# A change to a kernel

A Trainium2 kernel in Tile for eight cores. Each change is traced through the code before it is run; then its result is given, and at the end why.

## The inputs

From the reference program:

~~~python
D_MODEL = 1024
BATCH = 1
SEQ = 1024
DEPTH = 1
GRID_W = 64
CTX_LEN = 256
N_BRANCH = 4
D_A = D_MODEL // 2
SC_K = 3
D_NA = D_MODEL // 2
NA_HEADS = 8
NA_HD = D_NA // NA_HEADS
NA_KH = 8
NA_KW = 16
D_HY = D_MODEL // 2
HY_EMB = 33
HY_FH = 64
HY_SHIFT = 0.05
HY_FAST = 0.3
HY_SLOW = 1.5
HY_TARGET = 1e-2
D_CF = D_MODEL // 2
CF_K = 31
D_FF = ((8 * D_MODEL + 3 * 256 - 1) // (3 * 256)) * 256
EPS = 1e-6
OFF_A = 0
OFF_Q = OFF_A + 3 * D_A
OFF_K = OFF_Q + D_NA
OFF_V = OFF_K + D_NA
OFF_HY = OFF_V + D_NA
OFF_CF = OFF_HY + 3 * D_HY
OFF_G = OFF_CF + 2 * D_CF
N_IN = OFF_G + N_BRANCH * D_MODEL
kernel_name = 'hybrid_conv_na_hyena_conformer_dit_block'
~~~

## The kernel

This version passes the check below. Parts that the changes do not touch are left out, as marked.

~~~python
import math
import ml_dtypes
import numpy as np
import concourse.bass as bass
from concourse import mybir
AX = ("core_a", "core_b", "hbm")
BF = mybir.dt.bfloat16
F32 = mybir.dt.float32
ALU = mybir.AluOpType
ACTF = mybir.ActivationFunctionType
AXL = mybir.AxisListType
EPS = 1e-6
NEG = -1.0e9
MAGIC = 12582912.0
DBG = None
def input_shard_spec():
    return {
        "conv_a": (None, None, AX),
        "conv_d": (None, None, AX),
        "conv_d_b": (None, AX),
        "hy_skip": (None, AX),
        "rpb": (None, AX, None, None),
    }
def _consts():
    b16 = ml_dtypes.bfloat16
    i = np.arange(1024)
    perm = 2 * (i % 512) + i // 512
    ang = 2.0 * np.pi * np.outer(perm, perm).astype(np.float64) / 2048.0
    cm = np.cos(ang)
    sm = np.sin(ang)
    sm[0, :] = 0.0
    sm[:, 0] = 0.0
    alt = np.where(perm % 2 == 0, 1.0, -1.0)
    s0 = sm[0:128, :].copy()
    s0[0, :] = alt
    lay = lambda m: np.ascontiguousarray(m.reshape(8, 128, 1024).transpose(1, 0, 2)).astype(b16)
    t = np.linspace(0.0, 1.0, 1024, dtype=np.float32)[:, None]
    w = 2.0 * math.pi * np.arange(1024, dtype=np.float32)[:, None] / 1024
    f = np.linspace(1e-4, 15, 16, dtype=np.float32)[None, :]
    z = np.concatenate([t, np.cos(f * w), -np.sin(f * w)], axis=-1)[perm]
    deltas = np.abs(np.linspace(math.log(1e-2) / 1.5, math.log(1e-2) / 0.3, 512, dtype=np.float32))
    win = (np.exp(-t * deltas[None, :]) + 0.05)[perm]
    win = np.ascontiguousarray(win.reshape(8, 128, 512).transpose(1, 0, 2)).astype(b16)
    col = np.arange(64)
    oh = np.zeros((32, 64, 64), np.float32)
    for a in range(64):
        lo = min(max(col[a] - 8, 0), 48)
        for b in range(64):
            if lo <= col[b] < lo + 16:
                oh[col[b] - col[a] + 15, a, b] = 1.0
            else:
                oh[31, a, b] = NEG
    i2 = np.zeros((128, 64), np.float32)
    for s in range(2):
        i2[s * 64 + np.arange(64), np.arange(64)] = 1.0
    return dict(
        cm=lay(cm), sm=lay(sm), s0=s0.astype(b16), zt=np.ascontiguousarray(z.T).astype(np.float32), win=win,
        oh=oh.reshape(32, 4096).astype(b16), i2=i2.astype(b16), ident=np.eye(128).astype(b16),
    )
I32 = mybir.dt.int32
def kernel(tc, ins, outs):
    nc = tc.nc
    out = outs[0]
    G = [list(range(8))]
    C = {k: nc.inline_tensor(v, name="cst_" + k) for k, v in _consts().items()}
    V, S, P, T, Y = nc.vector, nc.scalar, nc.gpsimd, nc.tensor, nc.sync
    pid = Y.partition_id()
    msched = tc.manual_schedule()
    msched.__enter__()
    pcm = tc.sbuf_pool(name="persist", bufs=1)
    persist = pcm.__enter__()
    psum_cm = tc.psum_pool(name="ps", bufs=1)
    psum = psum_cm.__enter__()
    slot_cm = tc.sbuf_pool(name="slots", bufs=1)
    slots = slot_cm.__enter__()
    NSLOT = 14
    def mm_tile(nm, dt=F32, shape=(128, 512)):
        return psum.tile(list(shape), dt, name=nm, tag="mm", bufs=4)
    def tp_tile(nm, shape):
        return psum.tile(list(shape), BF, name=nm, tag="mm", bufs=4)
    def sc_tile(nm):
        return psum.tile([128, 1024], F32, name=nm, tag="sc", bufs=2)
    def slot(nm, shape, dt=BF):
        return slots.tile(list(shape), dt, name=nm, tag="s8", bufs=NSLOT)
    def dump(nm, ap):
        if DBG is not None:
            d = DBG(nm, list(ap.shape), ap.dtype)
            nc.sync.dma_start(out=d, in_=ap)
    ident = persist.tile([128, 128], BF, name="ident")
    vecA = persist.tile([128, 96], F32, name="vecA")
    vecB = persist.tile([128, 64], F32, name="vecB")
    nhalf = persist.tile([128, 16], F32, name="nhalf")
    ones = persist.tile([128, 128], BF, name="ones")
    mLall = persist.tile([128, 32], F32, name="mLall")
    mLall3 = mLall[:].rearrange("p (R f) -> p R f", R=8)
    siluT = persist.tile([128, 8, 2], BF, name="siluT")
    gd = persist.tile([128, 8, 512], BF, name="gd")
    aD = persist.tile([128, 8, 64], BF, name="aD")
    hyD = persist.tile([128, 8, 64], BF, name="hyD")
    cfD = persist.tile([128, 8, 64], BF, name="cfD")
    atD = persist.tile([128, 8, 64], BF, name="atD")
    xt = persist.tile([128, 1024], BF, name="xt")
    g1b = persist.tile([128, 1024], BF, name="g1b")
    vt = persist.tile([128, 10, 64], BF, name="vt")
    qT = persist.tile([64, 8, 128], BF, name="qT")
    kT = persist.tile([64, 10, 128], BF, name="kT")
    BT = persist.tile([128, 14, 64], BF, name="BT")
    BI = persist.tile([128, 5, 128], BF, name="BI")
    asrc = persist.tile([128, 8, 64], BF, name="asrc")
    mL = persist.tile([128, 4], F32, name="mL")
    A2 = persist.tile([128, 8], F32, name="A2")
    ecm = tc.sbuf_pool(name="early", bufs=1, side="right")
    E = ecm.__enter__()
    hcm = tc.sbuf_pool(name="hyena", bufs=1)
    H = hcm.__enter__()
    def rsqrt(o, x, n, pool, nm):
        t = pool.tile([128, n], F32, name="nt_" + nm, tag="nt", bufs=2)
        y = pool.tile([128, n], F32, name="ny_" + nm, tag="ny", bufs=2)
        V.tensor_scalar(out=t[:].bitcast(I32), in0=x.bitcast(I32), scalar1=1, scalar2=None, op0=ALU.logical_shift_right)
        V.tensor_scalar(out=y[:].bitcast(I32), in0=t[:].bitcast(I32), scalar1=-1, scalar2=0x5F3759DF, op0=ALU.mult, op1=ALU.add)
        for it in range(3):
            V.tensor_tensor(out=t[:], in0=y[:], in1=y[:], op=ALU.mult)
            V.scalar_tensor_tensor(out=t[:], in0=t[:], scalar=-0.5, in1=x, op0=ALU.mult, op1=ALU.mult)
            V.scalar_tensor_tensor(out=(o if it == 2 else y[:]), in0=t[:], scalar=1.5, in1=y[:], op0=ALU.add, op1=ALU.mult)
    cur = []
    def open_2(dsts, stream):
        cm = tc.collective(replica_groups=G, shared_outs=list(dsts), sems=2, stream=stream)
        cc = cm.__enter__()
        for d, sem in reversed(list(zip(dsts, cc.sems))):
            cur.append((cm, cc, d, sem, d is dsts[-1]))
    def open_x(dst, stream):
        cm = tc.collective(replica_groups=G, shared_outs=[dst], sems=1, stream=stream)
        cc = cm.__enter__()
        cur.append((cm, cc, dst, cc.sems[0], True))
    def send_x(src, **kw):
        cm, cc, dst, sem, last = cur.pop()
        cc.remote_dma_broadcast_einops(dst, src, remote_sem=sem, **kw)
        cc.wait_inc(sem, 16, acquire=[dst])
        if last:
            cm.__exit__(None, None, None)
    AG = dict(repeat="R p f -> S p R f")
    A2A = dict(rearrange="R p S f -> S p R f")
    A2AB = dict(rearrange="R (sg p) (S n) -> S (R p) sg n", sizes=dict(p=16))
    hxs = [slot(f"hx{h}", [128, 8, 4, 128]) for h in range(2)]
    for h in range(2):
        P.memset(hxs[h][:, 0, 0, 0:1], 0.0)
    stC = E.tile([16, 128], BF, name="stC")
    stA = E.tile([72, 128], BF, name="stA")
    fw = E.tile([64, 256], BF, name="fw")
    stF = E.tile([4, 64], BF, name="stF")
    zt = E.tile([33, 128], F32, name="zt")
    stB = E.tile([46, 128], BF, name="stB")
    i2 = E.tile([128, 64], BF, name="i2")
    rT = E.tile([32, 15], BF, name="rT")
    wqkv = E.tile([128, 8, 192], BF, name="wqkv")
    xr = [slot(f"xr{h}", [128, 4, 1024]) for h in range(2)]
    xv = ins["x"][0].rearrange("(R p) d -> p R d", p=128)
    ct = slot("ct", [128, 2, 1024])
    wmE = slot("wmE", [128, 8, 256])
    Y.dma_start(out=xt[:], in_=ins["x"][0][bass.ds(pid * 128, 128), :])
    S.dma_start(out=stC[0:8, :], in_=ins["c"][0].rearrange("(a b) -> a b", b=128))
    S.dma_start(out=stC[8:16, :], in_=ins["c_ctx"][:].rearrange("(a b) -> a b", b=128))
    S.dma_start(out=ident[:], in_=C["ident"][:])
    S.dma_start(out=stA[0:48, :], in_=ins["b_mod"][0].rearrange("(a b) -> a b", b=128))
    S.dma_start(out=stA[48:56, :], in_=ins["g_norm1"][0].rearrange("(a b) -> a b", b=128))
    S.dma_start(out=stA[56:64, :], in_=ins["g_norm2"][0].rearrange("(a b) -> a b", b=128))
    for i, n in enumerate(("filt_b1", "filt_b2", "filt_b3", "filt_freq")):
        P.dma_start(out=stF[i:i + 1, :], in_=ins[n][:, :])
    P.dma_start(out=fw[0:33, 0:64], in_=ins["filt_w1"][0])
    P.dma_start(out=fw[:, 64:128], in_=ins["filt_w2"][0])
    P.dma_start(out=fw[:, 128:192], in_=ins["filt_w3"][0])
    P.memset(rT[:], 1.0)
    for h in range(2):
        Y.dma_start(out=wmE[:, 4 * h:4 * h + 4, :],
                    in_=ins["w_mod"][0][512 * h:512 * h + 512, bass.ds(pid * 256, 256)].rearrange("(k p) c -> p k c", p=128))
    Y.dma_start(out=zt[:], in_=C["zt"][:, bass.ds(pid * 128, 128)])
    for R in range(4):
        for g in range(2):
            Y.dma_start(out=xr[0][:, R, 512 * g:512 * g + 512], in_=xv[:, R, 512 * g:512 * g + 512])
    for s in range(3):
        Y.dma_start(out=wqkv[:, :, s * 64:(s + 1) * 64],
                    in_=ins["w_in"][0][:, bass.ds(pid * 64 + 1536 + 512 * s, 64)].rearrange("(k p) c -> p k c", p=128))
    for R in range(4):
        Y.dma_start(out=xr[1][:, R, :], in_=xv[:, 4 + R, :])
    Y.dma_start(out=stB[0:31, 0:64], in_=ins["conv_d"][0])
    Y.dma_start(out=stB[31:32, 0:64], in_=ins["conv_d_b"][:, :])
    Y.dma_start(out=stB[32:33, 0:64], in_=ins["hy_skip"][:, :])
    Y.dma_start(out=stB[33:36, 0:64], in_=ins["conv_a"][0])
    for r in range(2):
        Y.dma_start(out=ct[:, r, :], in_=ins["ctx"][0][128 * r:128 * r + 128, :])
    Y.dma_start(out=stB[45:46, 0:64], in_=ins["q_gain"][:, :])
    Y.dma_start(out=stB[45:46, 64:128], in_=ins["k_gain"][:, :])
    for s in range(3):
        Y.dma_start(out=stB[36 + 3 * s:39 + 3 * s, 0:64], in_=ins["conv_h"][0][:, bass.ds(pid * 64 + 512 * s, 64)])
    Y.dma_start(out=i2[:], in_=C["i2"][:])
    Y.dma_start(out=stA[64:68, :].rearrange("g (R p) -> g R p", R=8), in_=ins["ln_g"][0].rearrange("(R g p) -> g R p", g=4, p=16))
    Y.dma_start(out=stA[68:72, :].rearrange("g (R p) -> g R p", R=8), in_=ins["ln_b"][0].rearrange("(R g p) -> g R p", g=4, p=16))
    oh = slot("oh", [32, 4096])
    wsecall = slot("wsecall", [128, 8, 8, 64])
    wsec = {n: wsecall[:, i] for i, n in enumerate(("x1", "hv", "x0", "cg", "ca", "cgt", "xin", "bg"))}
    def load_sec(n, off):
        Y.dma_start(out=wsec[n], in_=ins["w_in"][0][:, bass.ds(pid * 64 + off, 64)].rearrange("(k p) c -> p k c", p=128))
    load_sec("x1", 3584)
    load_sec("hv", 4096)
    load_sec("x0", 3072)
    Y.dma_start(out=oh[:], in_=C["oh"][:])
    with nc.allow_non_contiguous_dma(reason="small"):
        Y.dma_start(out=rT[0:31, :], in_=ins["rpb"][0, 0].rearrange("a b -> b a"))
    w4 = E.tile([64, 2, 64], BF, name="w4")
    win = E.tile([128, 8, 64], BF, name="win")
    Y.dma_start(out=w4[:, 0, :], in_=ins["filt_w4"][0][:, bass.ds(pid * 64, 64)])
    Y.dma_start(out=w4[:, 1, :], in_=ins["filt_w4"][0][:, bass.ds(pid * 64 + 512, 64)])
    Y.dma_start(out=win[:], in_=C["win"][:, :, bass.ds(pid * 64, 64)])
    load_sec("cg", 5120)
    load_sec("ca", 4608)
    load_sec("cgt", 1024)
    load_sec("xin", 0)
    load_sec("bg", 512)
    wmL = slot("wmL", [128, 8, 512])
    for h in range(4):
        Y.dma_start(out=wmL[:, 2 * h:2 * h + 2, :],
                    in_=ins["w_mod"][0][256 * h:256 * h + 256, bass.ds(pid * 512 + 2048, 512)].rearrange("(k p) c -> p k c", p=128))
    wg = slot("wg", [128, 8, 512])
    for h in range(4):
        Y.dma_start(out=wg[:, 2 * h:2 * h + 2, :],
                    in_=ins["w_in"][0][256 * h:256 * h + 256, bass.ds(pid * 512 + 5632, 512)].rearrange("(k p) c -> p k c", p=128))
    Cm = [slot(f"Cm{h}", [128, 4, 1024]) for h in range(2)]
    Sm = [slot(f"Sm{h}", [128, 4, 1024]) for h in range(2)]
    S0 = H.tile([128, 1024], BF, name="S0")
    for h in range(2):
        for k in range(4):
            Y.dma_start(out=Cm[h][:, k, :], in_=C["cm"][:, 4 * h + k, :])
    for h in range(2):
        for k in range(4):
            Y.dma_start(out=Sm[h][:, k, :], in_=C["sm"][:, 4 * h + k, :])
    Y.dma_start(out=S0[:], in_=C["s0"][:])
    wo = [slot(f"wo{h}", [128, 4, 1024]) for h in range(2)]
    wb = {}
    def load_wb(n, key):
        wb[n] = slot("wb_" + n, [128, 4, 1024])
        for g in range(4):
            if n == "na":
                Y.dma_start(out=wb[n][:, g, :], in_=ins[key][0][g * 128:(g + 1) * 128, :])
            else:
                Y.dma_start(out=wb[n][:, g, :], in_=ins[key][0].rearrange("(R g p) c -> g R p c", g=4, p=16)[g])
    for h in range(2):
        for k in range(4):
            Y.dma_start(out=wo[h][:, k, :], in_=ins["w_o"][0][512 * h + 128 * k:512 * h + 128 * k + 128, :])
    load_wb("cf", "w_d_out")
    load_wb("a", "w_a_out")
    load_wb("hy", "w_h_out")
    load_wb("na", "w_na_out")
    wfi = []
    wi = ins["w_ffn_in"][0]
    for c in range(11):
        t = slot(f"wfi{c}", [128, 8, 2, 256])
        for h in range(2):
            for k in range(2):
                Y.dma_start(out=t[:, 4 * k:4 * k + 4, h, :],
                        in_=wi[512 * k:512 * k + 512, 2816 * h + 256 * c:2816 * h + 256 * c + 256].rearrange("(k p) c -> p k c", p=128))
        wfi.append(t)
    wfo = []
    for c in range(6):
        nj = 4 if c < 5 else 2
        t = slot(f"wfo{c}", [128, nj, 1024])
        for j in range(nj):
            Y.dma_start(out=t[:, j, :], in_=ins["w_ffn_out"][0][512 * c + 128 * j:512 * c + 128 * j + 128, :])
            wfo.append(t[:, j])
    mEall = E.tile([128, 8, 5], F32, name="mEall")
    open_x(mEall[:], "m")
    V.memset(nhalf[:], -0.5)
    V.memset(ones[:], 1.0)
    tC = tp_tile("tC", (128, 16))
    T.transpose(out=tC[:], in_=stC[:], identity=ident[0:16, 0:16])
    st = E.tile([128, 4], F32, name="st")
    rs = E.tile([128, 12], F32, name="rs")
    j0 = E.tile([128, 1024], BF, name="j0", tag="j2", bufs=3)
    S.activation(out=siluT[:].rearrange("p k j -> p j k"), in_=tC[:].rearrange("p (j k) -> p j k", j=2), func=ACTF.Silu)
    S.activation(out=j0[:], in_=xt[:], func=ACTF.Square, accum_out=st[:, 0:1])
    mE = E.tile([128, 5], F32, name="mE")
    V.tensor_scalar(out=mE[:, 4:5], in0=st[:, 0:1], scalar1=1.0 / 1024, scalar2=EPS, op0=ALU.mult, op1=ALU.add)
    P.tensor_tensor(out=mE[:, 4:5], in0=mE[:, 4:5], in1=nhalf[:, 0:1], op=ALU.pow)
    psm = mm_tile("psm", shape=(128, 2, 2))
    for j in range(2):
        for k in range(8):
            T.matmul(psm[:, j, :], lhsT=wmE[:, k, j * 128:(j + 1) * 128], rhs=siluT[:, k, :], start=(k == 0), stop=(k == 7))
    V.tensor_copy(out=mE[:, 0:4], in_=psm[:].rearrange("p a b -> p (a b)"))
    send_x(mE[:], **AG)
    h3all = E.tile([64, 8, 128], BF, name="h3all", tag="j2", bufs=3)
    open_x(h3all[:], "f")
    tA = tp_tile("tA", (128, 64))
    T.transpose(out=tA[:], in_=stA[0:64, :], identity=ident[0:64, 0:64])
    V.tensor_copy(out=vecA[:, 0:64], in_=tA[:])
    bmod = vecA[:, 0:48]
    gn1 = vecA[:, 48:56]
    gn2 = vecA[:, 56:64]
    fwf = E.tile([64, 192], F32, name="fwf")
    fb = E.tile([64, 4], F32, name="fb")
    tF = tp_tile("tF", (64, 4))
    T.transpose(out=tF[:], in_=stF[:], identity=ident[0:4, 0:4])
    V.tensor_copy(out=fb[:], in_=tF[:])
    V.tensor_scalar(out=fb[:, 3:4], in0=fb[:, 3:4], scalar1=1.0 / (2 * math.pi), scalar2=None, op0=ALU.mult)
    V.tensor_copy(out=fwf[0:33, 0:64], in_=fw[0:33, 0:64])
    V.tensor_copy(out=fwf[:, 64:192], in_=fw[:, 64:192])
    h3 = E.tile([64, 128], BF, name="h3")
    fstate = [zt]
    def filt_layer(l):
        kk = 33 if l == 0 else 64
        psf = mm_tile(f"psf{l}", shape=(64, 128))
        T.matmul(psf[:], lhsT=fwf[0:kk, l * 64:(l + 1) * 64], rhs=fstate[0][0:kk, :], start=True, stop=True)
        arg = E.tile([64, 128], F32, name=f"arg{l}", tag="arg", bufs=2)
        V.tensor_scalar(out=arg[:], in0=psf[:], scalar1=fb[:, l:l + 1], scalar2=fb[:, 3:4], op0=ALU.add, op1=ALU.mult)
        rnd = E.tile([64, 128], F32, name=f"rnd{l}", tag="rnd")
        V.tensor_scalar(out=rnd[:], in0=arg[:], scalar1=MAGIC, scalar2=MAGIC, op0=ALU.add, op1=ALU.subtract)
        V.tensor_tensor(out=arg[:], in0=arg[:], in1=rnd[:], op=ALU.subtract)
        nxt = h3 if l == 2 else E.tile([64, 128], F32, name=f"h{l}", tag="hcur", bufs=2)
        S.activation(out=nxt[:], in_=arg[:], func=ACTF.Sin, scale=6.283184)
        fstate[0] = nxt
    filt_layer(0)
    dgx = H.tile([128, 10, 128], BF, name="dgx", tag="d25")
    Amod = E.tile([128, 2, 8], F32, name="Amod")
    Bmod = E.tile([128, 2, 8], F32, name="Bmod")
    mEv = E.tile([128, 16, 2], F32, name="mEv")
    V.tensor_copy(out=mEv[:].rearrange("p (R j) t -> p R (j t)", j=2), in_=mEall[:, :, 0:4])
    for t in range(2):
        V.tensor_tensor(out=Bmod[:, t, :], in0=mEv[:, 0:8, t], in1=bmod[:, 0:8], op=ALU.add)
        V.scalar_tensor_tensor(out=Amod[:, t, :], in0=mEv[:, 8:16, t], scalar=1.0, in1=bmod[:, 8:16], op0=ALU.add, op1=ALU.add)
        V.tensor_tensor(out=Amod[:, t, :], in0=Amod[:, t, :], in1=gn1, op=ALU.mult)
    def diag(R):
        sc_ = mEall[:, R, 4:5] if R < 8 else rs[:, R:R + 1]
        V.tensor_scalar(out=dgx[:, R, :], in0=ident[:], scalar1=sc_, scalar2=None, op0=ALU.mult)
    def affine(i, o, src, t, k):
        if i % 2 == 0:
            S.activation(out=o, in_=src, func=ACTF.Identity, scale=Amod[:, t, k:k + 1], bias=Bmod[:, t, k:k + 1])
        else:
            V.tensor_scalar(out=o, in0=src, scalar1=Amod[:, t, k:k + 1], scalar2=Bmod[:, t, k:k + 1], op0=ALU.mult, op1=ALU.add)
    def x_transpose(h, k):
        ps = mm_tile(f"xT{h}{k}", shape=(128, 4, 128))
        for r in range(4):
            T.matmul(ps[:, r, :], lhsT=xr[h][:, r, 128 * k:128 * k + 128], rhs=dgx[:, 4 * h + r, :], start=True, stop=True)
        affine(k, hxs[h][:, k], ps[:], 0, k)
    qkv_ps = {}
    def qkv(b):
        ps = sc_tile(f"psq{b}")
        for i in range(2):
            for r in range(2):
                R = 2 * i + r
                for k in range(8):
                    T.matmul(ps[:, 512 * i + 192 * r:512 * i + 192 * r + 192], lhsT=hxs[b][:, k, R, :], rhs=wqkv[:, k, :], start=(k == 0), stop=(k == 7))
        qkv_ps[b] = [(ps[:, 512 * i:512 * i + 384].rearrange("p (r c) -> p r c", r=2), 2) for i in range(2)]
    for R in range(8):
# ... lines 352 to 363 left out
    def norm_a(b):
        pss = qkv_ps[b]
        ss = E.tile([128, 12], F32, name=f"ss{b}", tag="ss", bufs=2)
        n = sum(2 * nh for _, nh in pss)
        for i, (ps, nh) in enumerate(pss):
            sq = E.tile([128, 2, 128], F32, name=f"sq{b}{i}", tag="sq", bufs=2)
            S.activation(out=sq[:, :, 0:64 * nh], in_=ps[:, :, 0:64 * nh], func=ACTF.Square)
            V.tensor_reduce(out=ss[:, 4 * i:4 * i + 2 * nh].rearrange("p (a h) -> p a h", h=nh),
                            in_=sq[:, :, 0:64 * nh].rearrange("p a (h d) -> p a h d", d=64), axis=AXL.X, op=ALU.add)
            S.copy(out=vt[:, 4 * b + 2 * i:4 * b + 2 * i + 2, :], in_=ps[:, :, 64 * nh:64 * nh + 64])
        V.tensor_scalar(out=ss[:, 0:n], in0=ss[:, 0:n], scalar1=1.0 / 64, scalar2=EPS, op0=ALU.mult, op1=ALU.add)
        rq = E.tile([128, 12], F32, name=f"rq{b}", tag="rq", bufs=2)
        P.tensor_tensor(out=rq[:, 0:n], in0=ss[:, 0:n], in1=nhalf[:, 0:n], op=ALU.pow)
        return rq
    def norm_b(b, rq):
        qns = []
        for i, (ps, nh) in enumerate(qkv_ps[b]):
            qn = E.tile([128, 2, 128], BF, name=f"qn{b}{i}", tag="qn", bufs=3)
            V.tensor_tensor(out=qn[:, :, 0:64 * nh].rearrange("p a (h d) -> p a h d", d=64),
                            in0=ps[:, :, 0:64 * nh].rearrange("p a (h d) -> p a h d", d=64),
                            in1=rq[:, 4 * i:4 * i + 2 * nh].rearrange("p (a h) -> p a h", h=nh).unsqueeze(3).to_broadcast([128, 2, nh, 64]), op=ALU.mult)
            qns.append((qn, nh))
        return qns
    def norm_T(b, qns):
        for i, (qn, nh) in enumerate(qns):
            tq = tp_tile(f"tq{b}{i}", (64 * nh, 2, 128))
            for r in range(2):
                T.transpose(out=tq[:, r, :], in_=qn[:, r, 0:64 * nh], identity=ident[:])
            o = slice(4 * b + 2 * i, 4 * b + 2 * i + 2)
            if nh == 2:
                V.tensor_scalar(out=qT[:, o, :], in0=tq[0:64], scalar1=vecB[0:64, 45:46], scalar2=None, op0=ALU.mult)
                S.activation(out=kT[:, o, :], in_=tq[64:128], func=ACTF.Identity, scale=vecB[64:128, 45:46])
            else:
                o = slice(8, 10)
                V.tensor_scalar(out=kT[:, o, :], in0=tq[:], scalar1=kg0[:], scalar2=None, op0=ALU.mult)
    def hxp(h, k, s):
        return hxs[h][:, k].rearrange("p R (n s) -> p s R n", s=2)[:, s]
    def k1(nm, n=512):
        return H.tile([128, n], BF, name=nm, tag="k1", bufs=9)
    def section(n):
        ps = mm_tile("ps_" + n)
        for h in range(2):
            for k in range(8):
                for s in range(2):
                    T.matmul(ps[64 * s:64 * s + 64, 256 * h:256 * h + 256], lhsT=wsec[n][:, k, :], rhs=hxp(h, k, s),
                             start=(k == 0), stop=(k == 7))
        return ps
    def conv(nm, Wt, nt, src):
        ps = mm_tile("cv_" + nm)
        for j in range(nt):
            T.matmul(ps[:], lhsT=Wt[:, j].rearrange("p a b -> p (a b)"), rhs=src[:, j:j + 512], start=(j == 0), stop=(j == nt - 1))
        return ps
    def pad_tile(nm, pad):
        t = E.tile([128, 512 + 2 * pad], BF, name=nm, tag=f"pad{pad}", bufs=(3 if pad == 1 else 1))
        V.memset(t[:, 0:pad], 0.0)
        V.memset(t[:, 512 + pad:512 + 2 * pad], 0.0)
        return t
    j1 = E.tile([128, 1024], BF, name="j1", tag="j2", bufs=3)
    S.activation(out=j1[:], in_=ct[:, 0, :], func=ACTF.Square, accum_out=st[:, 1:2])
    j2 = E.tile([128, 1024], BF, name="j2", tag="j2", bufs=3)
    V.scalar_tensor_tensor(out=j2[:], in0=ct[:, 1, :], scalar=1.0, in1=ct[:, 1, :], op0=ALU.mult, op1=ALU.mult, accum_out=st[:, 2:3])
    V.tensor_scalar(out=rs[:, 8:10], in0=st[:, 1:3], scalar1=1.0 / 1024, scalar2=EPS, op0=ALU.mult, op1=ALU.add)
    P.tensor_tensor(out=rs[:, 8:10], in0=rs[:, 8:10], in1=nhalf[:, 0:2], op=ALU.pow)
    qkv(1)
    rq0 = norm_a(0)
    for R in (8, 9):
        diag(R)
    hc = H.tile([128, 8, 256], BF, name="hc", tag="c4")
    for k in range(0, 8, 2):
        ps = mm_tile(f"cT{k}", shape=(128, 2, 2, 128))
# ... lines 434 to 442 left out
    P.tensor_copy(out=stB[0:45, 64:128], in_=stB[0:45, 0:64])
    tB = tp_tile("tB", (128, 46))
    T.transpose(out=tB[:], in_=stB[:], identity=ident[0:46, 0:46])
    tL = tp_tile("tL", (128, 8))
    T.transpose(out=tL[:], in_=stA[64:72, :], identity=ident[64:72, 64:72])
    cpad = E.tile([128, 34 + 4 * 6], BF, name="cpad")
    Wd = E.tile([128, 17, 2, 64], BF, name="Wd")
    W3 = E.tile([128, 4, 3, 2, 64], BF, name="W3")
    P.memset(cpad[:], 0.0)
    V.tensor_copy(out=vecB[:, 0:46], in_=tB[:])
# ... lines 453 to 459 left out
        V.tensor_scalar(out=cpad[sl, 2 - s:2 - s + 31], in0=vecB[sl, 0:31], scalar1=0.5, scalar2=None, op0=ALU.mult)
# ... lines 461 to 465 left out
    V.tensor_copy(out=vecA[:, 64:72], in_=tL[:])
    V.tensor_scalar(out=vecB[0:64, 45:46], in0=vecB[0:64, 45:46], scalar1=0.125, scalar2=None, op0=ALU.mult)
    kg0 = E.tile([64, 1], F32, name="kg0")
    S.copy(out=kg0[:], in_=vecB[64:128, 45:46])
    eh = {n: pad_tile("eh_" + n, 1) for n in ("x1", "hv", "x0")}
    psx1 = section("x1")
    S.copy(out=eh["x1"][:, 1:513], in_=psx1[:])
# ... lines 473 to 480 left out
    V.tensor_copy(out=eh["hv"][:, 1:513], in_=pshv[:])
    for phi in range(2):
        P.tensor_tensor(out=Wd[:, :, phi, :], in0=i2[:].unsqueeze(1).to_broadcast([128, 17, 64]),
                        in1=cpad[:, 1 - phi:1 - phi + 33:2].unsqueeze(2).to_broadcast([128, 17, 64]), op=ALU.mult)
    for phi in range(2):
        b0 = 34 + 1 - phi
        P.tensor_tensor(out=W3[:, 0, :, phi, :], in0=i2[:].unsqueeze(1).to_broadcast([128, 3, 64]),
                        in1=cpad[:, b0:b0 + 5:2].unsqueeze(2).to_broadcast([128, 3, 64]), op=ALU.mult)
    psx0 = section("x0")
    S.copy(out=eh["x0"][:, 1:513], in_=psx0[:])
    q1n = norm_b(1, rq1)
    Tb = persist.tile([15, 4096], BF, name="Tb", tag="gs")
# ... lines 493 to 499 left out
    Td = nc.dram_tensor("bias_scratch", [15, 4096], BF)
    P.dma_start(out=Td[:], in_=Tb[:])
    for r in range(2):
        P.dma_start(out=BT[64 * r:64 * r + 64, :, :], in_=Td[1 - r:15 - r, :].rearrange("d (c e) -> c d e", c=64))
    norm_T(1, q1n)
    pc = conv("x1", W3[:, 2], 3, eh["x1"])
    x1s = k1("x1s")
    S.copy(out=x1s[:], in_=pc[:])
    pc = conv("hv", W3[:, 3], 3, eh["hv"])
    u = k1("u")
    V.tensor_tensor(out=u[:], in0=pc[:], in1=x1s[:], op=ALU.mult)
# ... lines 511 to 513 left out
    S.activation(out=thc[:], in_=pscg[:], func=ACTF.Tanh, scale=0.5)
    tu = tp_tile("tu", (128, 4, 128))
    for b in range(4):
        T.transpose(out=tu[:, b, :], in_=u[:, b * 128:(b + 1) * 128], identity=ident[:])
    uT = H.tile([128, 4, 2, 64], BF, name="uT")
    V.tensor_copy(out=uT[:].rearrange("p a b c -> p a (b c)"), in_=tu[:])
    psca = section("ca")
    V.scalar_tensor_tensor(out=ed[:, 8:520], in0=thc[:], scalar=1.0, in1=psca[:], op0=ALU.add, op1=ALU.mult)
    pc = conv("x0", W3[:, 1], 3, eh["x0"])
    x0s = k1("x0s")
    S.copy(out=x0s[:], in_=pc[:])
# ... lines 525 to 528 left out
    kpm = H.tile([128, 2, 8, 64], BF, name="kpm", tag="d25")
    tks = []
    for i, nm in ((0, "f"), (1, "b")):
# ... lines 532 to 534 left out
        tk = E.tile([128, 8, 64], F32, name="tk" + nm, tag="j2", bufs=3)
        V.tensor_tensor(out=tk[:], in0=psk[:], in1=win[:], op=ALU.mult)
# ... lines 537 to 539 left out
    V.tensor_tensor(out=kpm[:, 0], in0=tkf[:], in1=tk[:], op=ALU.add)
    V.tensor_tensor(out=kpm[:, 1], in0=tkf[:], in1=tk[:], op=ALU.subtract)
    dump("kpm", kpm[:])
    mones = H.tile([128, 1], BF, name="mones")
# ... lines 544 to 546 left out
    S.activation(out=cfo[:], in_=psd[:], func=ACTF.Identity, bias=vecB[:, 31:32])
# ... lines 548 to 551 left out
    ps = section("cgt")
    cgs = k1("cgs")
    S.copy(out=cgs[:], in_=ps[:])
    ps = section("xin")
    V.tensor_tensor(out=ea[:, 1:513], in0=ps[:], in1=cgs[:], op=ALU.mult)
    ps = section("bg")
    bgs = k1("bgs")
    S.copy(out=bgs[:], in_=ps[:])
    ps = conv("a", W3[:, 0], 3, ea)
    ao = k1("ao")
    V.tensor_tensor(out=ao[:], in0=ps[:], in1=bgs[:], op=ALU.mult)
# ... lines 563 to 569 left out
    V.tensor_copy(out=mL[:], in_=psl[:])
    send_x(mL[:], **AG)
    open_x(gd[:], "g")
    gsrc = persist.tile([128, 8, 4, 128], BF, name="gsrc", tag="gs")
    def gate(i):
        h, blk = i // 4, i % 4
        ps = mm_tile(f"psg{i}", shape=(128, 4, 128))
        for k in range(8):
            T.matmul(ps[:], lhsT=wg[:, k, 128 * blk:128 * blk + 128], rhs=hxs[h][:, k], start=(k == 0), stop=(k == 7))
        S.activation(out=gsrc[:, 4 * h:4 * h + 4, blk, :], in_=ps[:], func=ACTF.Tanh, scale=0.5)
# ... lines 580 to 583 left out
    def dft(M, rhs, nm):
        ps = mm_tile("dft" + nm, shape=(128, 8, 64))
        for ft in range(8):
            for kt in range(8):
                T.matmul(ps[:, ft, :], lhsT=M[kt // 4][:, kt % 4, ft * 128:(ft + 1) * 128], rhs=rhs(kt), start=(kt == 0), stop=(kt == 7))
        return ps
    def nyq(rhs, nm):
        ps = mm_tile("ny" + nm, shape=(1, 64))
        for kt in range(8):
            T.matmul(ps[:], lhsT=(ones[:, 0:1] if kt < 4 else mones[:]), rhs=rhs(kt), start=(kt == 0), stop=(kt == 7))
        return ps
# ... lines 595 to 597 left out
    KAB = H.tile([128, 2, 8, 64], F32, name="KAB", tag="c4")
    KA, KB = KAB[:, 0], KAB[:, 1]
    KN = H.tile([1, 64], F32, name="KN")
    qn0 = H.tile([1, 64], BF, name="qn0")
# ... lines 602 to 642 left out
    V.tensor_copy(out=BI[:].rearrange("p a b -> p (a b)"), in_=BT[:, 2:12, :].rearrange("p a b -> p (a b)"))
# ... lines 644 to 650 left out
    def scores(pr):
        inner = 2 <= pr <= 5
        t0 = pr - 2 if inner else (0 if pr < 2 else 4)
        nt = 5 if inner else 4
        W = nt * 128 + 256
        sc = sc_tile(f"sc{pr}")
        q = qT[:, pr, :]
        if inner:
            b1, b2 = BIf[:, 0:512], BIf[:, 512:640]
        else:
            d0 = (t0 - pr + 3) * 128
            b1 = BTf[:, d0:d0 + 512]
        T.matmul(sc[:, 0:512], lhsT=q, rhs=kTf[:, t0 * 128:t0 * 128 + 512], start=True, stop=False)
        T.matmul(sc[:, 0:512], lhsT=ident[:], rhs=b1, start=False, stop=True)
        if inner:
            T.matmul(sc[:, 512:640], lhsT=q, rhs=kTf[:, (t0 + 4) * 128:(t0 + 5) * 128], start=True, stop=False)
            T.matmul(sc[:, 512:640], lhsT=ident[:], rhs=b2, start=False, stop=True)
        T.matmul(sc[:, nt * 128:nt * 128 + 256], lhsT=q, rhs=kTf[:, 1024:1280], start=True, stop=True)
        nmx = persist.tile([128, 1], F32, name=f"nmx{pr}", tag="nmx", bufs=3)
        V.tensor_reduce(out=nmx[:], in_=sc[:, 0:W], axis=AXL.X, op=ALU.max, negate=True)
        pe = persist.tile([128, 896], BF, name=f"pe{pr}", tag="pe", bufs=2)
        sm = persist.tile([128, 1], F32, name=f"sm{pr}", tag="smx", bufs=3)
        S.activation(out=pe[:, 0:W], in_=sc[:, 0:W], func=ACTF.Exp, bias=nmx[:], accum_out=sm[:])
        att[pr] = (t0, nt, pe, sm)
    def probs_T(pr):
        t0, nt, pe, sm = att[pr]
        rsm = persist.tile([128, 1], F32, name=f"rsm{pr}", tag="rsm", bufs=3)
        V.reciprocal(out=rsm[:], in_=sm[:])
        n1 = 4
        tpa = tp_tile(f"tpa{pr}", (128, 4, 128))
        for j in range(n1):
            T.transpose(out=tpa[:, j, :], in_=pe[:, j * 128:(j + 1) * 128], identity=ident[:])
        tpb = tp_tile(f"tpb{pr}", (128, 3, 128))
        for j in range(n1, nt + 2):
            T.transpose(out=tpb[:, j - n1, :], in_=pe[:, j * 128:(j + 1) * 128], identity=ident[:])
        pT = persist.tile([128, 7, 128], BF, name=f"pT{pr}", tag="pT", bufs=2)
        S.copy(out=pT[:, 0:n1, :], in_=tpa[:])
        V.tensor_copy(out=pT[:, n1:nt + 2, :], in_=tpb[:, 0:nt + 2 - n1, :])
        att[pr] = (t0, nt, pT, rsm)
    def values(pr):
        t0, nt, pT, rsm = att[pr]
        po = mm_tile(f"po{pr}", shape=(128, 64))
        for j in range(nt + 2):
            vi = t0 + j if j < nt else 8 + j - nt
            T.matmul(po[:], lhsT=pT[:, j, :], rhs=vt[:, vi, :], start=(j == 0), stop=(j == nt + 1))
        V.tensor_scalar(out=asrc[:, pr, :], in0=po[:], scalar1=rsm[:], scalar2=None, op0=ALU.mult)
    def gate_diag(nm, vec, eng, sc_=None):
        dgs = []
        for h in range(2):
            dg = persist.tile([128, 4, 128], BF, name=f"dg_{nm}{h}", tag="dg", bufs=2)
            if sc_ is None:
                eng.tensor_tensor(out=dg[:], in0=ident[:].unsqueeze(1).to_broadcast([128, 4, 128]),
                                  in1=vec[:, 4 * h:4 * h + 4].unsqueeze(2).to_broadcast([128, 4, 128]), op=ALU.mult)
            else:
                for k in range(4):
                    eng.tensor_scalar(out=dg[:, k, :], in0=ident[:], scalar1=vec[:, 4 * h + k:4 * h + k + 1], scalar2=sc_, op0=ALU.mult, op1=ALU.mult)
            dgs.append(dg)
        return dgs
    def gate_mm(gb, dgs):
        for h in range(2):
            psb = mm_tile(f"psb_{gb.name}{h}", shape=(128, 4, 128))
            T.matmul(psb[:], lhsT=ones[:], rhs=dgs[h][:], start=True, stop=True)
            S.copy(out=gb[:, 512 * h:512 * h + 512], in_=psb[:].rearrange("p a b -> p (a b)"))
    def ml_rows(i):
        if i == 0:
            V.tensor_tensor(out=mLall[:], in0=mLall[:], in1=bmod[:, 16:48], op=ALU.add)
            V.scalar_tensor_tensor(out=A2[:], in0=mLall[:, 16:24], scalar=1.0, in1=gn2, op0=ALU.add, op1=ALU.mult)
            gate_mm(g1b, gate_diag("g1", mLall[:, 0:8], V, 0.5))
            hold["a2"] = gate_diag("a2", A2, P)
# ... lines 720 to 724 left out
        if i == 2:
            gate_mm(g2b, hold["g2"])
            V.tensor_copy(out=b2c[:], in_=mLall[:, 8:16])
            tb2 = tp_tile("tb2", (8, 128))
            T.transpose(out=tb2[:], in_=b2c[:], identity=ident[:])
            S.copy(out=b2r[:], in_=tb2[:])
            V.tensor_copy(out=sel[:], in_=ident[0:8, 0:8].unsqueeze(2).to_broadcast([8, 8, 128]))
        if i == 3:
            S.copy(out=cft[:], in_=cfD[:].rearrange("p (s g) n -> p g s n", s=2))
            tc1 = tp_tile("tc1", (128, 4, 128))
            for g in range(4):
                T.transpose(out=tc1[:, g, :], in_=cft[:, g].rearrange("p a b -> p (a b)"), identity=ident[:])
            V.bn_stats(out=bns[:], in_=tc1[:].rearrange("p a b -> p (a b)"))
            S.copy(out=cn[:], in_=tc1[:].rearrange("p a b -> p (a b)"))
            V.bn_aggr(out=mv[:], in_=bns[:])
        if i == 4:
            V.tensor_scalar(out=mv[:, 1:2], in0=mv[:, 1:2], scalar1=EPS, scalar2=None, op0=ALU.add)
            rsqrt(rv[:], mv[:, 1:2], 1, B, "rv")
            V.tensor_scalar(out=cn[:], in0=cn[:], scalar1=mv[:, 0:1], scalar2=rv[:], op0=ALU.subtract, op1=ALU.mult)
    ecm.__exit__(None, None, None)
    bcm = tc.sbuf_pool(name="tail", bufs=1, side="right", reuse_waits="tile")
    B = bcm.__enter__()
    g2b = B.tile([128, 1024], BF, name="g2b")
    a2b = B.tile([128, 1024], BF, name="a2b")
    b2c = B.tile([128, 8], BF, name="b2c")
    b2r = B.tile([8, 128], BF, name="b2r")
    sel = B.tile([8, 8, 128], BF, name="sel")
    cft = B.tile([128, 4, 2, 64], BF, name="cft")
    lcf = B.tile([128, 4, 128], BF, name="lcf")
    lna = B.tile([128, 4, 128], BF, name="lna")
    cn = B.tile([128, 512], BF, name="cn")
    bns = B.tile([128, 6], F32, name="bns")
    mv = B.tile([128, 2], F32, name="mv")
    rv = B.tile([128, 1], F32, name="rv")
    WQ = (352, 320, 224, 128)
    ogs = B.tile([128, 8, 1024], BF, name="ogs")
    mT = B.tile([128, 8, 128], BF, name="mT")
    prod = [B.tile([128, 512], BF, name=f"prod{i}") for i in range(2)]
    def conf_norm():
        tc2 = tp_tile("tc2", (128, 4, 128))
        for g in range(4):
            T.transpose(out=tc2[:, g, :], in_=cn[:, g * 128:(g + 1) * 128], identity=ident[:])
        for g in range(4):
            S.activation(out=lcf[:, g, :], in_=tc2[:, g, :], func=ACTF.Silu, scale=vecA[:, 64 + g:65 + g], bias=vecA[:, 68 + g:69 + g])
    scores(0)
    for pr in range(6):
        scores(pr + 1)
        if pr < 5:
            hyena(pr)
            probs_T(pr)
            if pr > 0:
                values(pr - 1)
            ml_rows(pr)
    probs_T(5)
    values(4)
    hyena(5)
    scores(7)
    values(5)
    probs_T(6)
    hcm.__exit__(None, None, None)
    bcm2 = tc.sbuf_pool(name="tail2", bufs=1, reuse_waits="tile")
    B2 = bcm2.__enter__()
    rhs_of = {
        "cf": lambda g: lcf[:, g, :].rearrange("p (s n) -> p n s", s=2),
        "hy": lambda g: hyD[:].rearrange("p (s g) n -> p g n s", s=2)[:, g],
        "a": lambda g: aD[:].rearrange("p (s g) n -> p g n s", s=2)[:, g],
        "na": lambda g: lna[:, g, :],
    }
    mTf = mT[:].rearrange("p a b -> p (a b)")
    started = set()
    def merge(n, h):
        bi = dict(a=0, na=1, hy=2, cf=3)[n]
        ps = mm_tile(f"pb{n}{h}", shape=(128, 4, 128))
        for blk in range(4):
            for g in range(4):
                T.matmul(ps[:, blk, :], lhsT=wb[n][:, g, 512 * h + 128 * blk:512 * h + 128 * blk + 128], rhs=rhs_of[n](g),
                         start=(g == 0), stop=(g == 3))
        psf_ = ps[:].rearrange("p a b -> p (a b)")
        gsl = gd[:, 2 * bi + h, :]
        mh = mTf[:, 512 * h:512 * h + 512]
        if h not in started:
            started.add(h)
            V.scalar_tensor_tensor(out=mh, in0=gsl, scalar=1.0, in1=psf_, op0=ALU.add, op1=ALU.mult)
        else:
            pr_ = prod[h]
            V.scalar_tensor_tensor(out=pr_[:], in0=gsl, scalar=1.0, in1=psf_, op0=ALU.add, op1=ALU.mult)
            V.tensor_tensor(out=mh, in0=mh, in1=pr_[:], op=ALU.add)
    merge("a", 0)
    values(6)
    merge("a", 1)
    probs_T(7)
    values(7)
    send_x(asrc[:], **A2A)
    conf_norm()
    x1p = [sc_tile(f"x1p{h}") for h in range(2)]
    for h in range(2):
        T.matmul(x1p[h][:, 0:512], lhsT=ident[:], rhs=xt[:, 512 * h:512 * h + 512], start=True, stop=False)
    for h in range(2):
        merge("hy", h)
    for h in range(2):
        merge("cf", h)
    ta = tp_tile("ta", (128, 4, 128))
    atf = atD[:].rearrange("p a b -> p (a b)")
    for g in range(4):
        T.transpose(out=ta[:, g, :], in_=atf[:, g * 128:(g + 1) * 128], identity=ident[:])
    S.copy(out=lna[:], in_=ta[:])
    for h in range(2):
        merge("na", h)
    dump("mT", mT[:])
    for kh in range(2):
        for h in range(2):
            hs = slice(512 * h, 512 * h + 512)
            for k in range(4 * kh, 4 * kh + 4):
                T.matmul(x1p[h][:, 0:512], lhsT=mT[:, k, :], rhs=wo[k // 4][:, k % 4, hs], start=False, stop=(k == 7))
    x1b = B2.tile([128, 1024], BF, name="x1b")
    ss2 = B2.tile([128, 2], F32, name="ss2")
    h2 = B2.tile([128, 8, 128], BF, name="h2")
    jk = B2.tile([128, 512], BF, name="jk")
    rs2 = B2.tile([128, 1], F32, name="rs2")
    S.activation(out=jk[:], in_=x1p[0][:, 0:512], func=ACTF.Square, accum_out=ss2[:, 0:1])
    V.tensor_tensor(out=x1b[:, 0:512], in0=x1p[0][:, 0:512], in1=a2b[:, 0:512], op=ALU.mult)
    V.tensor_scalar(out=rs2[:], in0=ss2[:, 0:1], scalar1=1.0 / 1024, scalar2=EPS, op0=ALU.mult, op1=ALU.add)
    S.activation(out=jk[:], in_=x1p[1][:, 0:512], func=ACTF.Square, accum_out=ss2[:, 1:2])
    V.scalar_tensor_tensor(out=rs2[:], in0=ss2[:, 1:2], scalar=1.0 / 1024, in1=rs2[:], op0=ALU.mult, op1=ALU.add)
    P.tensor_tensor(out=rs2[:], in0=rs2[:], in1=nhalf[:, 0:1], op=ALU.pow)
    V.tensor_tensor(out=x1b[:, 512:1024], in0=x1p[1][:, 0:512], in1=a2b[:, 512:1024], op=ALU.mult)
    dg2 = B2.tile([128, 128], BF, name="dg2")
    V.tensor_scalar(out=dg2[:], in0=ident[:], scalar1=rs2[:], scalar2=None, op0=ALU.mult)
    ths = [mm_tile(f"th{q}", shape=(128, 4, 128)) for q in range(2)]
    for q in range(2):
        T.matmul(ths[q][:], lhsT=b2r[:], rhs=sel[:, 4 * q:4 * q + 4, :], start=True, stop=False)
    for q in range(2):
        for k in range(4):
            c0 = 128 * (4 * q + k)
            T.matmul(ths[q][:, k, :], lhsT=x1b[:, c0:c0 + 128], rhs=dg2[:], start=False, stop=(k == 3))
    S.copy(out=h2[:, 0:4, :], in_=ths[0][:])
    V.tensor_copy(out=h2[:, 4:8, :], in_=ths[1][:])
    aT = B2.tile([128, 22, 128], BF, name="aT")
    for c in range(11):
        ps = mm_tile(f"pf{c}", shape=(128, 4, 128))
        for j in range(4):
            for k in range(8):
                T.matmul(ps[:, j, :], lhsT=wfi[c][:, k, j // 2, 128 * (j % 2):128 * (j % 2) + 128], rhs=h2[:, k, :], start=(k == 0), stop=(k == 7))
        sa = B2.tile([128, 2, 128], BF, name=f"sa{c}", tag="sa", bufs=2)
        S.activation(out=sa[:], in_=ps[:, 0:2], func=ACTF.Silu)
        V.tensor_tensor(out=aT[:, 2 * c:2 * c + 2, :], in0=ps[:, 2:4], in1=sa[:], op=ALU.mult)
    ov = out[0].rearrange("(R p) d -> p R d", p=128)
    co = tc.collective(replica_groups=G, shared_outs=[ogs[:]], sems=4, stream="o")
    cc = co.__enter__()
    q0 = 0
    for q, QW in enumerate(WQ):
        qs = slice(q0, q0 + QW)
        q0 += QW
        ps = mm_tile(f"pz{q}", shape=(128, QW))
        for j in range(22):
            T.matmul(ps[:], lhsT=aT[:, j, :], rhs=wfo[j][:, qs], start=(j == 0), stop=(j == 21))
        ot = B2.tile([128, 352], F32, name=f"ot{q}", tag="ot", bufs=2)
        V.tensor_tensor(out=ot[:, 0:QW], in0=ps[:], in1=g2b[:, qs], op=ALU.mult)
        ob = B2.tile([128, QW], BF, name=f"ob{q}")
        for h in range(2):
            a, b = max(qs.start, 512 * h), min(qs.stop, 512 * h + 512)
            if a < b:
                V.tensor_tensor(out=ob[:, a - qs.start:b - qs.start], in0=ot[:, a - qs.start:b - qs.start],
                                in1=x1p[h][:, a - 512 * h:b - 512 * h], op=ALU.add)
        cc.remote_dma_broadcast_einops(ogs[:, :, qs], ob[:], remote_sem=cc.sems[q], repeat="R p f -> S p R f")
        cc.wait_inc(cc.sems[q], 16, acquire=[ogs[:, :, qs]])
        Y.dma_start(out=ov[:, 0:4, qs], in_=ogs[:, 0:4, qs])
        S.dma_start(out=ov[:, 4:8, qs], in_=ogs[:, 4:8, qs])
    co.__exit__(None, None, None)
    for cm in (bcm2, bcm, slot_cm, psum_cm, pcm):
        cm.__exit__(None, None, None)
    msched.__exit__(None, None, None)
~~~

## The check

Each version is built for the chip and then run in the instruction-level simulator with its race detector on. The run must end, and the outputs must be finite and agree with the reference within bounds. A version can fail by a data race, a semaphore race, a deadlock, NaN or inf, wrong values, a read of memory that it has not written, or a refusal by the build. The simulator fills memory that was never written with NaN and refuses most reads of bytes that still belong to an earlier tile. Tile gives a tile its slot at its first write; tiles of one tag take their slots in the order in which the code first writes them, while other ready work may be reordered; a deadlock over slots is found when the kernel is built. The race detector takes semaphore waits and drains, with what follows from them, as order. Queue order serves between TensorE's matmuls and transposes, except in the row-tile case below; on another engine it does not order a compute instruction's write after an earlier compute instruction's read, whatever the distance. It also counts as data races, when nothing orders them, two engines on one PSUM bank and 32-partition quadrant, reads included; two matmuls from different row tiles of one tiling mode into one bank and quadrant; and two Pool instructions in which different Q7 cores both read or both write the same 16 partitions, the cores being counted from each operand's start partition. A wait on an engine's compute instruction covers its earlier compute instructions. Most reads of SBUF or PSUM bytes last written under another tensor's name are refused, padding included.

## Change 1, to the kernel above

~~~diff
--- before.py
+++ after.py
@@ -3,6 +3,7 @@
 import numpy as np
 import concourse.bass as bass
 from concourse import mybir
+from concourse.replica_groups import PhysicalAddress, get_dma_mask_from_physical, logical_to_physical_core_id
 AX = ("core_a", "core_b", "hbm")
 BF = mybir.dt.bfloat16
 F32 = mybir.dt.float32
@@ -13,6 +14,11 @@
 NEG = -1.0e9
 MAGIC = 12582912.0
 DBG = None
+def _rank(arm, r):
+    phys = logical_to_physical_core_id(arm.logical - arm.logical % 8 + r, arm.node_id_4)
+    pa = PhysicalAddress.from_phys(phys, node_id=arm.node_id_4)
+    mask = get_dma_mask_from_physical(arm.pa.phys, phys)
+    return dict(pid=pa.pnc, routing_id=pa.rid, dma_engine_mask=mask), mask.bit_count()
 def input_shard_spec():
     return {
         "conv_a": (None, None, AX),
@@ -250,22 +256,26 @@
     load_wb("a", "w_a_out")
     load_wb("hy", "w_h_out")
     load_wb("na", "w_na_out")
+    par = pid % 2
     wfi = []
     wi = ins["w_ffn_in"][0]
-    for c in range(11):
-        t = slot(f"wfi{c}", [128, 8, 2, 256])
-        for h in range(2):
-            for k in range(2):
+    for c in range(6):
+        nw = 256 if c < 5 else 128
+        t = slot(f"wfi{c}", [128, 8, 2, nw])
+        for k in range(2):
+            for h in range(2):
                 Y.dma_start(out=t[:, 4 * k:4 * k + 4, h, :],
-                        in_=wi[512 * k:512 * k + 512, 2816 * h + 256 * c:2816 * h + 256 * c + 256].rearrange("(k p) c -> p k c", p=128))
-        wfi.append(t)
+                            in_=wi[512 * k:512 * k + 512, bass.ds(par * 1408 + 2816 * h + 256 * c, nw)].rearrange("(k p) c -> p k c", p=128))
+        for e in range(nw // 128):
+            wfi.append(t[:, :, :, 128 * e:128 * e + 128])
     wfo = []
-    for c in range(6):
-        nj = 4 if c < 5 else 2
+    for c in range(3):
+        nj = 4 if c < 2 else 3
         t = slot(f"wfo{c}", [128, nj, 1024])
         for j in range(nj):
-            Y.dma_start(out=t[:, j, :], in_=ins["w_ffn_out"][0][512 * c + 128 * j:512 * c + 128 * j + 128, :])
-            wfo.append(t[:, j])
+            Y.dma_start(out=t[:, j, :], in_=ins["w_ffn_out"][0][bass.ds(par * 1408 + 512 * c + 128 * j, 128), :])
+            wfo.append(t[:, j, :])
+    ogs = [slot(f"ogs{h}", [128, 8, 512]) for h in range(2)]
     mEall = E.tile([128, 8, 5], F32, name="mEall")
     open_x(mEall[:], "m")
     V.memset(nhalf[:], -0.5)
@@ -756,8 +766,8 @@
     bns = B.tile([128, 6], F32, name="bns")
     mv = B.tile([128, 2], F32, name="mv")
     rv = B.tile([128, 1], F32, name="rv")
-    WQ = (352, 320, 224, 128)
-    ogs = B.tile([128, 8, 1024], BF, name="ogs")
+    rp = B.tile([128, 2, 512], BF, name="rp")
+    h2i = B.tile([128, 8, 128], BF, name="h2i")
     mT = B.tile([128, 8, 128], BF, name="mT")
     prod = [B.tile([128, 512], BF, name=f"prod{i}") for i in range(2)]
     def conf_norm():
@@ -815,6 +825,22 @@
     probs_T(7)
     values(7)
     send_x(asrc[:], **A2A)
+    co = tc.collective(replica_groups=G, shared_outs=[h2i[:], rp[:], ogs[0][:], ogs[1][:]], sems=6, stream="o")
+    cc = co.__enter__()
+    def to_peer(dst, src, sem):
+        for arm in tc.SwitchCoreId([mybir.EngineType.Pool], n=256):
+            to, n = _rank(arm, arm.logical % 8 ^ 1)
+            cc.remote_dma(dst, src, remote_sem=cc.sems[sem], **to)
+            cc.wait_inc(cc.sems[sem], n, acquire=[dst])
+    def to_first(dst_of, src, sem, col):
+        for arm in tc.SwitchCoreId([mybir.EngineType.Pool, mybir.EngineType.SP, mybir.EngineType.Activation], n=256):
+            me = arm.logical % 8
+            to, _ = _rank(arm, 0)
+            cc.remote_dma(dst_of(me), src, remote_sem=cc.sems[sem], **to)
+            if me == 0:
+                cc.wait_inc(cc.sems[sem], sum(_rank(arm, r)[1] for r in range(8)), acquire=[dst_of(slice(0, 8))])
+                Y.dma_start(out=ov[:, 0:4, col], in_=dst_of(slice(0, 4)))
+                S.dma_start(out=ov[:, 4:8, col], in_=dst_of(slice(4, 8)))
     conf_norm()
     x1p = [sc_tile(f"x1p{h}") for h in range(2)]
     for h in range(2):
@@ -836,9 +862,13 @@
             hs = slice(512 * h, 512 * h + 512)
             for k in range(4 * kh, 4 * kh + 4):
                 T.matmul(x1p[h][:, 0:512], lhsT=mT[:, k, :], rhs=wo[k // 4][:, k % 4, hs], start=False, stop=(k == 7))
+    aT = B2.tile([128, 11, 2, 128], BF, name="aT")
+    h2 = B2.tile([128, 8, 2, 128], BF, name="h2")
+    h2o = B2.tile([128, 8, 128], BF, name="h2o")
+    sp = B2.tile([128, 2, 512], BF, name="sp")
+    ob = B2.tile([128, 2, 512], BF, name="ob")
     x1b = B2.tile([128, 1024], BF, name="x1b")
     ss2 = B2.tile([128, 2], F32, name="ss2")
-    h2 = B2.tile([128, 8, 128], BF, name="h2")
     jk = B2.tile([128, 512], BF, name="jk")
     rs2 = B2.tile([128, 1], F32, name="rs2")
     S.activation(out=jk[:], in_=x1p[0][:, 0:512], func=ACTF.Square, accum_out=ss2[:, 0:1])
@@ -857,39 +887,43 @@
         for k in range(4):
             c0 = 128 * (4 * q + k)
             T.matmul(ths[q][:, k, :], lhsT=x1b[:, c0:c0 + 128], rhs=dg2[:], start=False, stop=(k == 3))
-    S.copy(out=h2[:, 0:4, :], in_=ths[0][:])
-    V.tensor_copy(out=h2[:, 4:8, :], in_=ths[1][:])
-    aT = B2.tile([128, 22, 128], BF, name="aT")
+    S.copy(out=h2o[:, 0:4, :], in_=ths[0][:])
+    V.tensor_copy(out=h2o[:, 4:8, :], in_=ths[1][:])
+    to_peer(h2i[:], h2o[:], 0)
+    V.tensor_copy(out=h2[:, :, 0, :], in_=h2o[:])
+    S.copy(out=h2[:, 0:4, 1, :], in_=h2i[:, 0:4, :])
+    V.tensor_copy(out=h2[:, 4:8, 1, :], in_=h2i[:, 4:8, :])
+    for j in range(11):
+        P.tensor_tensor(out=wfo[j], in0=wfo[j], in1=g2b[:], op=ALU.mult)
+    x1s = B2.tile([128, 2, 512], F32, name="x1s")
+    for h in range(2):
+        S.copy(out=x1s[:, h, :], in_=x1p[h][:, 0:512])
     for c in range(11):
-        ps = mm_tile(f"pf{c}", shape=(128, 4, 128))
-        for j in range(4):
+        ps = mm_tile(f"pf{c}", shape=(128, 2, 2, 128))
+        for e in range(2):
             for k in range(8):
-                T.matmul(ps[:, j, :], lhsT=wfi[c][:, k, j // 2, 128 * (j % 2):128 * (j % 2) + 128], rhs=h2[:, k, :], start=(k == 0), stop=(k == 7))
+                T.matmul(ps[:, e], lhsT=wfi[c][:, k, e, :], rhs=h2[:, k], start=(k == 0), stop=(k == 7))
         sa = B2.tile([128, 2, 128], BF, name=f"sa{c}", tag="sa", bufs=2)
-        S.activation(out=sa[:], in_=ps[:, 0:2], func=ACTF.Silu)
-        V.tensor_tensor(out=aT[:, 2 * c:2 * c + 2, :], in0=ps[:, 2:4], in1=sa[:], op=ALU.mult)
+        S.activation(out=sa[:], in_=ps[:, 0], func=ACTF.Silu)
+        V.tensor_tensor(out=aT[:, c], in0=ps[:, 1], in1=sa[:], op=ALU.mult)
     ov = out[0].rearrange("(R p) d -> p R d", p=128)
-    co = tc.collective(replica_groups=G, shared_outs=[ogs[:]], sems=4, stream="o")
-    cc = co.__enter__()
-    q0 = 0
-    for q, QW in enumerate(WQ):
-        qs = slice(q0, q0 + QW)
-        q0 += QW
-        ps = mm_tile(f"pz{q}", shape=(128, QW))
-        for j in range(22):
-            T.matmul(ps[:], lhsT=aT[:, j, :], rhs=wfo[j][:, qs], start=(j == 0), stop=(j == 21))
-        ot = B2.tile([128, 352], F32, name=f"ot{q}", tag="ot", bufs=2)
-        V.tensor_tensor(out=ot[:, 0:QW], in0=ps[:], in1=g2b[:, qs], op=ALU.mult)
-        ob = B2.tile([128, QW], BF, name=f"ob{q}")
-        for h in range(2):
-            a, b = max(qs.start, 512 * h), min(qs.stop, 512 * h + 512)
-            if a < b:
-                V.tensor_tensor(out=ob[:, a - qs.start:b - qs.start], in0=ot[:, a - qs.start:b - qs.start],
-                                in1=x1p[h][:, a - 512 * h:b - 512 * h], op=ALU.add)
-        cc.remote_dma_broadcast_einops(ogs[:, :, qs], ob[:], remote_sem=cc.sems[q], repeat="R p f -> S p R f")
-        cc.wait_inc(cc.sems[q], 16, acquire=[ogs[:, :, qs]])
-        Y.dma_start(out=ov[:, 0:4, qs], in_=ogs[:, 0:4, qs])
-        S.dma_start(out=ov[:, 4:8, qs], in_=ogs[:, 4:8, qs])
+    sem = 3
+    def partial(h):
+        ps = mm_tile(f"pz{h}")
+        for j in range(11):
+            T.matmul(ps[:], lhsT=aT[:, j, 1, :], rhs=wfo[j][:, 512 * h:512 * h + 512], start=(j == 0), stop=(j == 10))
+        S.copy(out=sp[:, h, :], in_=ps[:])
+        to_peer(rp[:, h, :], sp[:, h, :], 1 + h)
+    partial(0)
+    partial(1)
+    for h, a, b in ((0, 0, 512), (1, 0, 256), (1, 256, 512)):
+        ps = mm_tile(f"po{h}{a}", shape=(128, b - a))
+        for j in range(11):
+            T.matmul(ps[:], lhsT=aT[:, j, 0, :], rhs=wfo[j][:, 512 * h + a:512 * h + b], start=(j == 0), stop=False)
+        T.matmul(ps[:], lhsT=ident[:], rhs=rp[:, h, a:b], start=False, stop=True)
+        V.tensor_tensor(out=ob[:, h, a:b], in0=x1s[:, h, a:b], in1=ps[:], op=ALU.add)
+        to_first(lambda m: ogs[h][:, m, a:b], ob[:, h, a:b], sem, slice(512 * h + a, 512 * h + b))
+        sem += 1
     co.__exit__(None, None, None)
     for cm in (bcm2, bcm, slot_cm, psum_cm, pcm):
         cm.__exit__(None, None, None)
~~~

### Trace

1. The hunks, in order.
 - Imports and `_rank`: destination core, routing id and engine mask of rank r, plus that mask's bit count.
 - Weights: `par = pid % 2`; `wfi` becomes 6 slot tiles holding 11 views, `wfo` 3 tiles holding 11 views; `ogs` moves from pool B to two tiles of tag `s8`.
 - Pool B: loses `ogs`, gains `rp` and `h2i`.
 - After `send_x(asrc[:], **A2A)`: one collective with four shared outs and 6 semaphores; helpers `to_peer` and `to_first`.
 - B2: `aT` and `h2` take a token-half axis; `h2o`, `sp`, `x1s` are new.
 - FFN: own and peer tokens through half the hidden width; Pool scales `wfo` by `g2b`; partial sums are exchanged; results go to rank 0 in three pieces, on sems 3, 4, 5.

2. Weight indices. D_FF is 8959 // 768 * 256 = 2816, and half is 1408 = 11 * 128.
 - `wfi`, c=0: columns par*1408 + 2816h, width 256. Last, c=5, par=1, h=1: 1408 + 2816 + 1280 = 5504, width 128, ending at 5632 = 2 * 2816, exactly the bound. Views: 5*2 + 1 = 11.
 - `wfo`: 4 + 4 + 3 = 11 views; the last row block starts at 1408 + 1024 + 256 = 2688 and ends at 2816.
 - The tile index h (gate or up) matches `wfi[c][:, k, e, :]`. Every byte of each view is loaded before use.

3. FFN shapes. `ps` is (128,2,2,128) fp32, 512 words, one bank. `ps[:, e]` takes rhs `h2[:, k]`, [128,2,128], so N=256. Group e=0 finishes its eight matmuls before e=1 starts. Does the second `start` hurt the first? The Trainium skill's PSUM page says the first matmul of a group clears the written bits over the whole bank but leaves the data; e=0 adds nothing later, so its sums stand. `sa` and `aT[:, c]` are both [128,2,128], and the multiply has a single PSUM input.

4. Arithmetic. On core m, index 0 is own tokens and index 1 is those of core m^1. `partial(h)` contracts `aT[:, j, 1, :]` with m's half of the weights and sends to the peer's `rp[:, h, :]`. The peer adds its own half from `aT[:, j, 0, :]` and then `ident @ rp`. Together the two parities cover all 22 blocks. `g2b` comes from a matmul with `ones`, so it is equal on every partition; scaling the columns of `wfo` equals scaling the product. The residual enters through `x1s`. The algebra matches, with only bf16 rounding added.

5. Slots. Fourteen of 8 KiB. The first fourteen tiles are hx 2, xr 2, ct, wmE, oh, wsecall, wmL, wg, Cm 2, Sm 2. Then wo 2 and wb 4 make 20, wfi 26, wfo 29, ogs 31. Does opening the collective before `merge("hy", h)` lock up? Live at that stage: wo 2 + wfi 6 + wfo 3 + ogs 2 = 13, leaving room for one more, `wb["na"]`. So `ogs[1]` needs the a, hy and cf tiles freed. Their merges need PE, Vector, `conf_norm` on Scalar, and gates already gathered; none needs `h2i` or Pool work written after the opening. The handshake then completes before `h2o` is sent. The dependencies form no cycle.

6. `to_peer`. `cc.remote_dma(...)` is followed by a wait for n, the bit count of the mask from this core to its peer. The arriving increments come from the peer's mask towards this core. Are the counts equal? The mask function's body is not printed; the pair is symmetric in position, and nothing shown makes the counts differ. Each of sems 0, 1, 2 has one sender and one wait, so no foreign increment can meet it. Both cores send before they wait, so the exchange cannot block on itself. Readers of `h2i` and `rp` follow the `acquire`.

7. `to_first`. All eight ranks write `ogs[h][:, me, a:b]` on rank 0, disjoint by `me`. Rank 0 waits once for the sum over r, on a separate semaphore per piece (3, 4, 5; six exist). In `to_first` the other ranks never wait on rank 0, so its blocking wait on Pool holds up only its own later pieces. `ov` is bound before the first call, and the lambda runs within the same trip. Later Vector writes to `ob[:, 1, 256:512]` miss the bytes being sent.

8. Output. Previously every core wrote all of `ov`; now only the arm with `me == 0` does. Columns 0..512, 512..768 and 768..1024 and rows 0:4 and 4:8 cover the whole of it on rank 0. Cores 1 to 7 leave their `out` unwritten. Whether the comparison reads those copies is not in the printed lines; this stays open.

9. Pool scaling. `P.tensor_tensor(out=wfo[j], in0=wfo[j], in1=g2b[:])` touches SBUF only, and all operands start at partition 0, so each Q7 core keeps to its own 16 partitions. `partial` reads `wfo[j]` from PE after this write, a tracked dependency. `g2b` is written in `ml_rows(2)`, long before.

10. Space. B changes by -16384 + 2048 + 2048 = -12288 bytes. B2 gains h2 2048, h2o 2048, sp 2048 and x1s 4096, and loses `ot` 2816; `aT` stays at 5632 and `ob` totals 2048 both times. That is +7424, so the sum shrinks.

11. PSUM. `x1p` keeps two sc tiles, four banks; mm uses four. `x1s` is copied by Scalar after the last `x1p` matmul, and Tile serialises pairs of engines on one bank. The names `pz0`, `po00`, `po1256` take turns on the mm tag.

12. Weighing. Indices, algebra, slots and semaphores close on the printed lines. What remains is the unwritten `out` on seven cores, which would fail on every schedule if those copies are compared, and the mask counts, which would hang if asymmetric. The riskiest new access is the remote write into recycled `ogs` slots, closed by `shared_outs=[h2i[:], rp[:], ogs[0][:], ogs[1][:]]` together with step 5. The forecast is a pass, with the output question as the main doubt.

Verdict before the run: it passes the check (chance of passing: 64 in 100).

### Result

The version passed the check.

## Why change 1 passed

A near version read memory that it had not written, or went out of bounds:

~~~text
concourse.bass_interp.WorkerFailure: Worker process crashed during simulation: 2 (exit code 1)
Worker 2 raised RuntimeError: Attempt to read data for sbuf tensor ogs0_322 (id: 69) accessed memory that's potentially conflicting with
- wb_hy_268 (line 90, id: 58)
~~~

From that version to this one:

~~~diff
--- before.py
+++ after.py
@@ -833,6 +833,6 @@
             cc.remote_dma(dst, src, remote_sem=cc.sems[sem], **to)
             cc.wait_inc(cc.sems[sem], n, acquire=[dst])
-    def to_first(dst_of, src, sem):
-        for arm in tc.SwitchCoreId([mybir.EngineType.Pool], n=256):
+    def to_first(dst_of, src, sem, col):
+        for arm in tc.SwitchCoreId([mybir.EngineType.Pool, mybir.EngineType.SP, mybir.EngineType.Activation], n=256):
             me = arm.logical % 8
             to, _ = _rank(arm, 0)
@@ -840,4 +840,6 @@
             if me == 0:
                 cc.wait_inc(cc.sems[sem], sum(_rank(arm, r)[1] for r in range(8)), acquire=[dst_of(slice(0, 8))])
+                Y.dma_start(out=ov[:, 0:4, col], in_=dst_of(slice(0, 4)))
+                S.dma_start(out=ov[:, 4:8, col], in_=dst_of(slice(4, 8)))
     conf_norm()
     x1p = [sc_tile(f"x1p{h}") for h in range(2)]
@@ -921,9 +923,6 @@
         T.matmul(ps[:], lhsT=ident[:], rhs=rp[:, h, a:b], start=False, stop=True)
         V.tensor_tensor(out=ob[:, h, a:b], in0=x1s[:, h, a:b], in1=ps[:], op=ALU.add)
-        to_first(lambda m: ogs[h][:, m, a:b], ob[:, h, a:b], sem)
+        to_first(lambda m: ogs[h][:, m, a:b], ob[:, h, a:b], sem, slice(512 * h + a, 512 * h + b))
         sem += 1
-        cs = slice(512 * h + a, 512 * h + b)
-        Y.dma_start(out=ov[:, 0:4, cs], in_=ogs[h][:, 0:4, a:b])
-        S.dma_start(out=ov[:, 4:8, cs], in_=ogs[h][:, 4:8, a:b])
     co.__exit__(None, None, None)
     for cm in (bcm2, bcm, slot_cm, psum_cm, pcm):
~~~

The easiest place to break is the read of `ogs` into `ov`. Every core gives `ogs` a recycled `s8` slot, but `to_first` sends every piece to rank 0, so only rank 0's copy is ever filled.

The change keeps the read with the data: under `if me == 0:` stand `cc.wait_inc(...)` with `acquire=[dst_of(slice(0, 8))]` and then both `dma_start` calls into `ov`. `wait_inc` itself executes nothing; those two reads, being later users of the acquired buffer, carry the wait for the summed count. `SwitchCoreId` now names SP and Activation because the two DMAs issue there.

The near version had the same sends and wait, but its `Y.dma_start` and `S.dma_start` stood after `to_first`, in code common to all cores. Worker 2, likely core 1, read `ogs0_322`, whose bytes were last written as `wb_hy_268`. No count could help, since nobody writes core 1's `ogs`.

The deciding rule is the check's, confirmed by the message: most reads of SBUF or PSUM bytes last written under another tensor's name are refused.

The peer exchange holds because each `to_peer` acquires its own `dst` on its own semaphore.

On a chip. No chip run of this version is shown, and a pass in the simulator leaves that open.

The trace in hindsight. The forecast was right. Step 8 came nearest: it saw that only the `me == 0` arm writes `ov`, yet treated this as an output doubt and never asked what a read of `ogs` on the other cores would find. Step 12 credited `shared_outs` and the slot count instead.

False is step 7, "its blocking wait on Pool holds up only its own later pieces": this `wait_inc` blocks nothing; later uses of the acquired buffer wait. Step 6 slips in the same way with "is followed by a wait for n" and "Both cores send before they wait": there too Pool waits for nothing at the `wait_inc`, and the later readers of `h2i` and `rp` wait.

Step 5's "The handshake then completes before `h2o` is sent" was a guess about the builder.

The pass settles two doubts for this check: unwritten `out` on seven cores is accepted, and the mask counts of each peer pair agree, since every announced count is waited for at the end and unequal masks would leave one of the two cores short.

To carry over. When a gather to all cores becomes a send to one core, check that every reader of the receiving buffer moves into that core's arm, after the acquire, because on the others the slot still holds an earlier tile's bytes.
